# A change to a kernel

A Trainium2 kernel in raw Bass. Each change is traced through the code before it is run; then its result is given, and at the end why.

## The inputs

From the reference program:

~~~python
D_MODEL = 1024
BATCH = 1
SEQ = 256
DEPTH = 1
PLE_DIM = 256
D_POOL = 512
POOL_WINDOWS = (2, 4, 8, 16)
N_POOL_GROUPS = len(POOL_WINDOWS)
POOL_GROUP = D_POOL // N_POOL_GROUPS
D_ATTN = D_MODEL - D_POOL
N_HEADS = 8
HEAD_DIM = D_ATTN // N_HEADS
MOBA_BLOCK = 256
MOBA_TOPK = 3
Q_CHUNK = 32
NUM_BUCKETS = 32
MAX_DISTANCE = 128
D_FF = 2816
CONV_WIDTH = 3
EPS = 1e-6
D_IN = D_POOL + 3 * D_ATTN
DEPTH_2 = 2
N_MEM = 256
N_MIXERS = 3
HEAD_DIM_2 = 64
MIX_HEADS = 12
MIX_WIDTH = MIX_HEADS * HEAD_DIM_2
XA_HEADS = 4
XA_WIDTH = XA_HEADS * HEAD_DIM_2
OUT_IN = MIX_WIDTH + XA_WIDTH
ROPE_THETA = 500000.0
ROT_DIM = HEAD_DIM_2 // 4
LN_EPS = 1e-5
RMS_EPS = 1e-6
DEEPNORM_ALPHA = (2.0 * DEPTH_2) ** 0.25
DEEPNORM_BETA = (8.0 * DEPTH_2) ** -0.25
NSA_KV_HEADS = 4
NSA_GROUP = MIX_HEADS // NSA_KV_HEADS
NSA_KV_WIDTH = NSA_KV_HEADS * HEAD_DIM_2
CMP_LEN = 32
CMP_STRIDE = 16
CMP_HIDDEN = 128
SEL_BLOCK = 64
SEL_TOPK = 16
WINDOW = 512
NSA_QBLOCK = 32
MLA_Q_RANK = 256
def setup_inputs(seed=0):
    out = dict(first_inputs(seed))
    for name, value in second_inputs(seed + 1).items():
        if name != "x":
            out[name + "_2"] = value
    return out
def setup_inputs(seed=0):
    import zlib
    import numpy as np
    out = dict(_drawn_inputs(seed))
    spreads = {}
    factors = {'conv_b': 3.584,
     'nsa_cmp_pe_2': 6.227,
     'mla_q_norm_2': 8.0,
     'mla_kv_norm_2': 8.0,
     'moe_b_grp_2': 6.314,
     'moe_b_exp_2': 8.0}
    for name, (base, spread) in spreads.items():
        noise = np.random.default_rng([zlib.crc32(name.encode()), seed]).standard_normal(out[name].shape)
        drawn = base * np.exp(spread * noise) if base else spread * noise
        out[name] = __import__('jax').numpy.asarray(drawn.astype(out[name].dtype))
    for name, factor in factors.items():
        out[name] = (out[name] * factor).astype(out[name].dtype)
    return out
~~~

## The kernel

This version passes the check below. Parts that the changes do not touch are left out, as marked.

~~~python
from contextlib import ExitStack
import numpy as np
import concourse.bass as bass
from concourse import mybir
F32 = mybir.dt.float32
F32R = mybir.dt.float32r
I32 = mybir.dt.int32
ALU = mybir.AluOpType
ACT = mybir.ActivationFunctionType
AX = mybir.AxisListType
T, D = 256, 1024
KC = 8
BIG = 1.0e30
DFF = 2816
NJ = DFF // 128
# ... lines 16 to 30 left out
def constants():
    ident = np.eye(128, dtype=np.float32)
# ... lines 33 to 58 left out
    return np.ascontiguousarray(np.concatenate(
        [ident, causal, np.ascontiguousarray(cok).reshape(128, 30), row,
         1024.0 * ident - (p < np.arange(128)[None, :]).astype(np.float32), np.ones((128, 128), np.float32),
         np.broadcast_to(-np.arange(CAP, dtype=np.float32), (128, CAP)),
         p - np.broadcast_to(CAP * (np.arange(32) // 4 % 4), (128, 32))], axis=1), np.float32), onehot
C_ID, C_MASK, C_COK, C_INV, C_CNT, C_RANK, C_UP, C_ONE, C_IOTA, C_TOK = 0, 128, 384, 414, 438, 502, 506, 634, 762, 794
C_ALL = C_TOK + 32
BLOCKS = [("g", 0), ("u", 0)]
for _p in range(1, 8):
# ... lines 68 to 74 stand in the diff
        self.fills, self.drains, self.at, self.turn, self.size = [0] * 8, [0] * 8, {}, 0, {}
        self.turn_side = 0
    def plan(self, stage, n, banks, own=True):
        self.size[stage] = n
        for i in range(n):
            b = banks[i % len(banks)]
            self.at[stage, i] = (b, self.fills[b], self.drains[b])
            self.fills[b] += own
            self.drains[b] += 1
    def work(self, stage, n, own=True):
# ... lines 85 to 94 left out
    def full(self, stage, i):
        b, f, _ = self.at[stage, i]
        return self.full_sem[b], f + 1
    def sem_full(self, stage, i):
        return self.full_sem[self.at[stage, i][0]]
    def sem_empty(self, stage, i):
        return self.evac_sem[self.at[stage, i][0]]
# ... lines 102 to 109 left out
class Own:
    def __init__(self, sem):
        self.sem, self.n = sem, 0
    def step(self, ins):
        self.n += 1
        ins.then_inc(self.sem, 1)
# ... lines 116 to 121 left out
def build(nc, ins, out, const, onehot, scratch):
    ctx = ExitStack()
    with ctx:
        def sb(name, shape, dt=F32):
            return ctx.enter_context(nc.sbuf_tensor(name, shape, dt))
        def sem(name):
            return ctx.enter_context(nc.semaphore(name))
        s_cst, s_mem, s_early, s_small, s_bias, s_p, s_out = (
            sem(f"s_{n}") for n in ("cst", "mem", "early", "small", "bias", "p", "out"))
        s_xin = [sem(f"s_xin{t}") for t in range(2)]
        s_w = [sem(f"s_w{i}") for i in range(3)]
        s_wh = [sem(f"s_wh{i}") for i in range(NHALF)]
        s_g = [sem(f"s_g{i}") for i in range(2)]
        s_cast, s_cut, s_pc = sem("s_cast"), sem("s_cut"), sem("s_pc")
        s_hi = sem("s_hi")
        s_act, s_dve = sem("s_act"), sem("s_dve")
        s_sq, s_ssq = sem("s_sq"), sem("s_ssq")
        s_var, s_rstd = sem("s_var"), sem("s_rstd")
        s_z = sem("s_z")
        s_x = [sem(f"s_x{t}") for t in range(2)]
        s_id = sem("s_id")
        s_gain = sem("s_gain")
        s_first = sem("s_first")
        s_relx, s_angle, s_trig = (
            sem(f"s_{n}") for n in ("relx", "angle", "trig"))
        s_mix = sem("s_mix")
# ... lines 148 to 162 stand in the diff
        B = Banks(psum, [sem(f"s_full{i}") for i in range(8)], [sem(f"s_evac{i}") for i in range(8)])
        slots = []
        for i in range(5):
            if i == 3:
                with ExitStack() as same:
                    pieces = [[same.enter_context(nc.sbuf_tensor(f"{n}{j}", [128, 1024], F32R))
                               for n in ("phi", "plo")] for j in range(4)]
            slots.append(sb(f"w{i}", [128, 4096]))
        x = sb("x", [128, 2, D])
        sb("line_gap", [128, 48])
        with ExitStack() as same:
            hTr, yTr = (same.enter_context(nc.sbuf_tensor(n, [128, KC, T], F32R)) for n in ("hTr", "yTr"))
        hT = sb("hT", [128, KC, T])
        yT = sb("yT", [128, KC, T])
        z = sb("z", [128, 2, D])
        cst = sb("cst", [128, C_ALL])
        colv = sb("colv", [128, 128])
        gain_rows = sb("gain_rows", [128, 2 * D])
        gains = [gain_rows[:, i * D:i * D + D] for i in range(2)]
        with ExitStack() as same:
            h2h, h2l = (same.enter_context(nc.sbuf_tensor(n, [128, NJ, T], F32R)) for n in ("h2h", "h2l"))
        with ExitStack() as same:
            arena_r = same.enter_context(nc.sbuf_tensor("arena_r", [128, 4224], F32R))
        arena = sb("arena", [128, ARENA])
        ring = sb("ring", [128, 5120])
        Pb, Tb = ([ring[:, b + i * 512:b + i * 512 + 512] for i in range(3)] for b in (0, 2048))
        Lb = [ring[:, b:b + 512] for b in (1536, 3584)]
        small = sb("small", [128, 1448])
        spare = sb("spare", [128, 2048])
        with ExitStack() as same:
            one_hots = same.enter_context(nc.sbuf_tensor("one_hots", [128, 2, 4, 2, CAP], F32R))
        mkT = sb("mkT", [128, 2, 2, T])
        with ExitStack() as same:
            hots = same.enter_context(nc.sbuf_tensor("hots", [128, 2, T], F32R))
        mv = sb("mv", [128, 2, 2, T])
        wge = sb("wge", [128, 2, KC, 20])
        bge = sb("bge", [128, 2, 20])
        with ExitStack() as same:
            turn_gate = same.enter_context(nc.sbuf_tensor("turn_gate", [128, 192], F32R))
        w2c = sb("w2c", [128, 2, 64])
        sb("turn_gate_end", [128, 64])
        ident = cst[:, C_ID:C_ID + 128]
# ... lines 205 to 217 left out
        PSC, QN, KN, CW, CB, NROWS = 16, 20, 22, 23, 89, 111
# ... lines 219 to 250 left out
        kcm = [kcp[:, 64:320].rearrange("p (h d) -> p h d", h=4), ar(256).rearrange("p (h d) -> p h d", h=4)]
        xqT = ar(2 * T).rearrange("p (c t) -> p c t", c=2)
        kvX = [ring[:, i * 1280:i * 1280 + 1280].rearrange("p (c t) -> p c t", c=5) for i in range(2)]
# ... lines 254 to 256 left out
        xg = arena[:, 10240:12288].rearrange("p (k s) -> p k s", k=KC)
        yes = [yT[:, 4 * i:4 * i + 4, :].rearrange("p c t -> p (c t)") for i in range(2)]
        y_parts = [yTr[:, 4 * i:4 * i + 4, :].rearrange("p c t -> p (c t)") for i in range(2)]
        slot_half = [[slots[i][:, h * 2048:h * 2048 + 2048] for h in range(2)] for i in range(5)]
# ... lines 261 to 277 stand in the diff
        ckT = ar(T).rearrange("p (c t) -> p c t", c=1)
        hf_ = hT[:, :, :].rearrange("p c t -> p (c t)")
        qks = [[a.rearrange("p (t h d) -> p t h d", t=2, h=4) for a in (ar(768), hf_[:, k * 768:k * 768 + 768])]
# ... lines 281 to 291 left out
        sq, rstd = sm(8), sm(4)
# ... lines 293 to 314 left out
        sgt = ang.rearrange("p k n -> p (k n)").rearrange("p (t n) -> p t n", t=2)
        hs = sm(2)
        hid = sm(120).rearrange("p (k n) -> p k n", k=2)
# ... lines 318 to 406 left out
        def half_number(kind, p, ee, ab):
            return 4 * BLOCKS.index((kind, p)) + 2 * ab + ee
        def expert(p, ee):
            return 4 * (2 * (p % 2) + ee) + p // 2
        def half_source(i, n):
            (kind, p), ab, ee = BLOCKS[n // 4], n // 2 % 2, n % 2
            w = ins[{"g": "moe_w_gate_2", "u": "moe_w_up_2", "d": "moe_w_down_2"}[kind]][i, expert(p, ee)]
            if kind == "d" and p == 7:
                return w[:, ab * 512:(ab + 1) * 512].rearrange("(c p) n -> p c n", p=128)
# ... lines 416 to 430 stand in the diff
        def hidden_rows(p, f):
            if p == 7:
                return slice(f * 128, f * 128 + 128)
            return slice(f // 2 * 256 + f % 2, f // 2 * 256 + 256, 2)
        def gathered(m, hf, b):
            return psum[(4 if m == 0 and hf else 2) + b]
        def tile_by_slots(m, hf, b, c):
            return gathered(m, hf, b)[:, c * 256:c * 256 + 256].rearrange("p (t g r) -> p t g r", t=2, g=4)
# ... lines 439 to 457 stand in the diff
        B.work("h1", 4)
        B.work("u", 2, own=False)
# ... lines 460 to 558 left out
                j.update(J=count, q0=tiles[-1], todo=[(q, s) for q, sp in enumerate(j["S"]) for s in range(sp[2] // 128)])
                tiles.append(tiles[-1] + len(j["S"]))
# ... lines 561 to 569 left out
        def sync_program(e):
# ... lines 571 to 578 left out
            def load(name, wait=True):
                u = name_of[name]
                if wait and u >= 3:
                    e.wait_ge(*consumed(names[u - 3]))
                for dst, src in units[u]["parts"]:
                    e.dma_start(dst(slots[u % 3]), src).then_inc(s_w[u % 3], 16)
            e.dma_start(x[:, 0, :], ins["x"][0, 0:128, :]).then_inc(s_xin[0], 16)
            e.dma_start(x[:, 1, :], ins["x"][0, 128:256, :]).then_inc(s_xin[1], 16)
            e.dma_start(ident, const[:, 0:128]).then_inc(s_id, 16)
# ... lines 588 to 591 left out
            at = 8
            for name, view in (("g_ffn_pre", 8), ("pool_scale", 4), ("mla_q_norm_2", 2),
# ... lines 594 to 599 left out
                e.dma_start(rows[at:at + view, :], src).then_inc(s_early, 16)
# ... lines 601 to 616 left out
            for i in range(2):
                for j in range(2):
                    k, half = slice(4 * j, 4 * j + 4), slice(512 * j, 512 * j + 512)
                    e.dma_start(wge[:, i, k, 0:4], ins["moe_w_grp_2"][i, half, :].rearrange("(p c) n -> p c n", c=NEAR)).then_inc(s_ln, 16)
                    e.dma_start(wge[:, i, k, 4:20], ins["moe_w_exp_2"][i, half, :].rearrange("(p c) n -> p c n", c=NEAR)).then_inc(s_ln, 16)
# ... lines 622 to 629 left out
            for name in names[names.index("mv0"):names.index("up2") + 1]:
                load(name)
            e.wait_ge(*B.full("h2a", 1))
            e.wait_ge(*B.full("h2b", 1))
            e.dma_start(pin, ins["p"][0, 0].rearrange("(t p) d -> p t d", p=128)).then_inc(s_p, 16)
            for i in range(2):
                for w, name in enumerate(("ln_g_2", "ln_b_2")):
                    e.dma_start(lncols[:, i, w, :].rearrange("p (j c) -> p j c", c=NEAR),
                                ins[name][i, 0].rearrange("(j p c) -> p j c", p=128, c=NEAR)).then_inc(s_ln, 16)
            for name in names[names.index("up3"):names.index("oa1") + 1]:
# ... lines 640 to 649 stand in the diff
                    if i == 0 and n == 1:
                        e.wait_ge(*B.full("qt", 2))
                    elif i == 0 and n == 2:
# ... lines 653 to 659 stand in the diff
                    elif i == 1 and n == 5:
                        e.wait_ge(*B.full("mt5", 1))
                    if n == 5:
# ... lines 663 to 673 stand in the diff
                n = e.value_load(most_i, min_val=0, max_val=T)
                before[i] = nc.cur_bb
# ... lines 676 to 690 stand in the diff
            for name in ("uq", "ukv", "ob1"):
                load(name)
            expert_loads(1, ("uq", "ukv", "ob1"), ())
            e.wait_ge(s_x[0], 7)
            e.dma_start(out[0, 0:128, :], x[:, 0, :]).then_inc(s_out, 16)
            for hf in range(2):
                e.wait_ge(s_x[1], 7 + hf)
                e.dma_start(out[0, 128:256, hf * 512:hf * 512 + 512], x[:, 1, hf * 512:hf * 512 + 512]).then_inc(s_out, 16)
            e.wait_ge(s_out, 48)
            e.br("end_sp")
            for i in range(2):
# ... lines 702 to 708 stand in the diff
                        e.wait_ge(s["uf"], 8 * p + 8)
                    expert_half(i, n)
                if after:
                    e.wait_ge(s["dn"], 16)
                    for name in after:
                        load(name, False)
                e.br(f"rest{i}_sp")
            nc.switch_bb("end_sp", before[1])
        def tensor_program(e):
# ... lines 718 to 756 left out
            def mem_v(i):
                e.wait_ge(*loaded(f"mv{i}"))
                wv = memory_weights(f"mv{i}")
                for t in range(2):
# ... lines 761 to 764 left out
                    ins_.then_inc(B.sem_full(f"mv{i}", t))
# ... lines 766 to 1083 left out
            e.wait_ge(s_rope, 6)
# ... lines 1085 to 1091 left out
            def experts(i):
                s = s_m[i]
                e.wait_ge(B.evac_sem[4], settled[f"moe{i}"][4])
                for t, hf in ((0, 0), (0, 1), (1, 0), (1, 1)):
# ... lines 1096 to 1101 left out
                    ins_.then_inc(B.sem_full(f"xr{i}{t}", hf))
                for t in range(2):
                    bk = claim(f"lg{i}{t}", 0)
                    for hf in range(2):
                        e.wait_ge(*B.empty(f"xr{i}{t}", hf))
# ... lines 1107 to 1139 left out
            def few_tokens(i, s):
                def gather(m, hf):
                    if m == 0:
                        e.wait_ge(s_pos, i + 1)
                        e.wait_ge(s_xh, 4 * i + 2 * hf + 2)
                    elif hf == 0:
# ... lines 1146 to 1149 left out
                        e.wait_ge(s["xa"], 2 * m + 1)
                        e.wait_ge(s["xb"], 2 * m + 1)
                    for b in range(2):
# ... lines 1153 to 1159 stand in the diff
                    for t in range(2):
                        e.matmul(psum[4 + 2 * t + hf][:, :], ident_r, res_parts[part][:, t, hf * 512:hf * 512 + 512],
                                 start=False, stop=False)
                def project(kind, p, bank):
                    if kind == "g" and p:
                        e.wait_ge(s["bb"], p)
                        e.wait_ge(s["gv"], 2 * p)
                    for ab in range(2):
                        if kind == "u" and p == 7 and ab:
                            e.wait_ge(s["rh"], 3)
                            for hf in range(2):
                                residual(0, hf)
                        e.wait_ge(s["xa"], 2 * (p // 2) + ab + 1)
                        e.wait_ge(s["xb"], 2 * (p // 2) + ab + 1)
                        for ee in range(2):
                            e.wait_ge(*half_loaded(i, half_number(kind, p, ee, ab)))
                        for c in range(4):
                            for ee in range(2):
                                k = 4 * ab + c
                                o = p % 2 * 128 + ee * 64
                                ins_ = e.matmul(bank[64 * ee:64 * ee + 64, :], xg[:, k, o:o + 64],
                                                half_view(i, kind, p, ee, ab)[:, c, :], start=(k == 0), stop=(k == 7))
                        ins_.then_inc(s["wf"])
                def slots_of(p):
                    e.wait_ge(s["sl"], p + 1)
                    e.wait_ge(s["gp"], 1)
# ... lines 1186 to 1191 left out
                def down(p):
# ... lines 1193 to 1195 left out
                    for part in range(2):
                        for ee in range(2):
                            e.wait_ge(*half_loaded(i, half_number("d", p, ee, part)))
# ... lines 1199 to 1207 left out
                        ins_.then_inc(s["wf"])
# ... lines 1209 to 1224 left out
                for p in range(8):
# ... lines 1226 to 1242 left out
                    for f in range(4):
                        ins_ = e.transpose(psum[1][:, f * 128:f * 128 + 128], middle[:, hidden_rows(p, f)], ident)
                    ins_.then_inc(s["tf"])
                e.wait_ge(s["rl"], 2)
                residual(1, 0)
# ... lines 1248 to 1255 stand in the diff
                    ins_.then_inc(s["xa"])
                e.wait_ge(s["xb"], 4)
                e.wait_ge(s_gate, i + 1)
                for t in range(2):
                    ins_ = e.transpose(psum[0][0:16, t * 128:t * 128 + 128], gate[:, t, :], ident)
                ins_.then_inc(s["gp"])
                def down(ex):
                    for hf in range(2):
                        e.wait_ge(*half_loaded(i, half_number("d", ex // 2, ex % 2, hf)))
# ... lines 1265 to 1272 left out
                    ins_.then_inc(s["dn"])
                for ex in range(16):
                    p, ee = ex // 2, ex % 2
                    for kind in "gu":
                        for ab in range(2):
                            e.wait_ge(*half_loaded(i, half_number(kind, p, ee, ab)))
                    if ex:
                        e.wait_ge(s["y0"], ex)
                    else:
                        e.wait_ge(s["mo"], 1)
                    o = expert(p, ee)
                    e.matmul(psum[0][:, 0:256], ident[0:16, o:o + 1].broadcast_to([16, 128]), gT[0:16, :],
                             start=True, stop=True).then_inc(s["gp"])
                    for f in range(4):
                        n = 4 * ex + f
                        bk = psum[1 + n % 3]
                        if n >= 3:
                            e.wait_ge(s["uv"], n - 2)
# ... lines 1291 to 1295 left out
                        ins_.then_inc(s["uf"])
# ... lines 1297 to 1302 left out
            for t in range(2):
                e.wait_ge(s_x[t], 5)
# ... lines 1305 to 1329 left out
            def project(n):
                part, kind = n // 2, n % 2
# ... lines 1332 to 1341 left out
            def turn_heads(n):
                part, kind = n // 2, n % 2
# ... lines 1344 to 1377 left out
        def vector_program(e):
# ... lines 1379 to 1405 left out
            def turned_low(stage, i0, t, dst):
                for c in range(2):
                    at = (slice(None), slice(4 * c, 4 * c + 4), slice(t * 128, t * 128 + 128))
# ... lines 1409 to 1425 left out
            def add_stats(stage, i, t, hf, full):
                half = slice(hf * 512, hf * 512 + 512)
# ... lines 1428 to 1449 left out
            def rope(x1, x2, k, lo, hi_, heads, tmp, p=128):
# ... lines 1451 to 1522 left out
            def gained_low(c, t):
                e.wait_ge(s_hi, hi.next())
                for q in range(4):
                    kc, at = 4 * c + q, slice(t * 128, t * 128 + 128)
# ... lines 1527 to 1648 left out
            def gated(t, hf):
                half = slice(hf * 512, hf * 512 + 512)
# ... lines 1651 to 1754 left out
            def mixed(stage, i, p0, ahead):
# ... lines 1756 to 1762 left out
                for t in range(2):
                    add_stats(stage, 2 + t, t, 1, (s_pc, 2 * p0 + (16 if t else 9)))
                    rooted.append(variance(t))
                    e.tensor_scalar(x[:, t, :], z[:, t, :], mvv[:, t, 0:1], None, ALU.subtract).then_inc(s_x[t])
# ... lines 1767 to 1774 left out
            def experts(i):
                s = s_m[i]
                oh4 = ohg.unsqueeze(3).broadcast_to([128, 2, 4, 4])
                for t in range(2):
                    e.wait_ge(*B.full(f"lg{i}{t}", 0))
# ... lines 1780 to 1797 left out
                e.wait_ge(*B.full(f"cn{i}", 0))
# ... lines 1799 to 1803 left out
                e.wait_ge(*B.full(f"ct{i}", 0))
# ... lines 1805 to 1810 left out
                places(0).then_inc(s_pos)
# ... lines 1812 to 1824 left out
            def places(m):
# ... lines 1826 to 1830 left out
            def gates(i):
# ... lines 1832 to 1842 left out
                own.step(e.tensor_tensor(m1, m1, gs, ALU.mult))
                settle()
# ... lines 1845 to 1861 stand in the diff
                settle()
            def spread_gains(i):
# ... lines 1864 to 1868 left out
            def finish_summed(i, s):
# ... lines 1870 to 1876 left out
                for t in range(2):
# ... lines 1878 to 1883 left out
                    for hf in range(2):
                        half = slice(hf * 512, hf * 512 + 512)
# ... lines 1886 to 1898 left out
            def few_tokens(i, s):
# ... lines 1900 to 1908 left out
                def keep(m, hf):
                    e.wait_ge(s["ga"], 4 * m + 2 * hf + 2)
                    if m:
                        e.wait_ge(s["wf"], block_done("u", 2 * m - 1))
# ... lines 1913 to 1936 left out
                ins_.then_inc(s["gp"])
                for p in range(8):
                    if p:
                        keep_slots(p)
                        if p in (1, 3, 5):
                            e.wait_ge(s["ga"], 4 * (p // 2) + 4)
                            places(p // 2 + 1).then_inc(s["pl"])
                        keep_down(p - 1)
                    if p == 7:
                        for t in range(2):
                            e.wait_ge(s["rh"], t + 1)
# ... lines 1948 to 1950 left out
                    e.wait_ge(s["wf"], block_done("u", p))
                    e.tensor_tensor(middle, middle, psum[1][:, :], ALU.mult).then_inc(s["hm"])
                    if p == 0:
                        keep_slots(0)
                    if p in (1, 3, 5):
# ... lines 1956 to 1970 stand in the diff
                        k = b // 2 * 4 + q
                        ins_ = e.tensor_scalar(xT_all[:, k, b % 2 * 128:b % 2 * 128 + 128], psum[4 + b][:, q * 128:q * 128 + 128],
                                               lncols[:, i, 0, k:k + 1], lncols[:, i, 1, k:k + 1], ALU.mult, ALU.add)
                    ins_.then_inc(s["xb"])
                e.wait_ge(s["gp"], 1)
                e.tensor_copy(gT[0:16, :], psum[0][0:16, 0:256]).then_inc(s["mo"])
                for n in range(64):
# ... lines 1978 to 1985 stand in the diff
            for t in range(2):
                turned_low("x4", 2 * t, t, (hTr, yTr))
# ... lines 1988 to 2001 left out
            for t in range(2):
                rope(pm[:, t, 384:400], pm[:, t, 400:416], t, 8, 24, [], tr).then_inc(s_mrope)
                e.wait_ge(s_mrope, t + 1)
            e.wait_ge(*B.full("cq", 0))
# ... lines 2006 to 2012 left out
            def project(n):
                part, kind = n // 2, n % 2
# ... lines 2015 to 2017 left out
                if part == 2:
                    e.wait_ge(*B.full("mt0", 1))
# ... lines 2020 to 2025 left out
            def turned_heads(n):
                part, kind = n // 2, n % 2
# ... lines 2028 to 2055 left out
        def scalar_program(e):
# ... lines 2057 to 2060 left out
            def evac(stage, i, dst, src, scale=None, full=None):
                e.wait_ge(*(full or B.full(stage, i)))
# ... lines 2063 to 2072 left out
            def turned_high(stage, i0, t, dst):
                for c in range(2):
                    at = (slice(None), slice(4 * c, 4 * c + 4), slice(t * 128, t * 128 + 128))
# ... lines 2076 to 2184 left out
            for u in range(NJ // 2):
                p0 = first_piece(f"up{u}")
                cast(p0 + 4, p0 + 8)
                for c, j in enumerate((2 * u, 2 * u + 1)):
# ... lines 2189 to 2191 left out
                    e.activation(cbs[j % 3], B.ap("up", j)[:, 0:256], ACT.Identity, bias=colv[:, CB + j:CB + j + 1],
                                 scale=colv[:, CW + 2 * NJ + j:CW + 2 * NJ + j + 1]).then_inc(s_cv1)
# ... lines 2194 to 2234 left out
            def hidden(kv):
                e.wait_ge(*B.full(f"ch{kv}", 0))
# ... lines 2237 to 2239 left out
                e.activation(hid[:, kv, :], b[:, 0:60], ACT.Silu, bias=hs[:, kv:kv + 1]).then_inc(B.sem_empty(f"ch{kv}", 0))
# ... lines 2241 to 2244 left out
            for kv in range(2):
                X = kvX[kv]
                for c in range(0, 5, 2):
                    i = 3 * kv + c // 2
                    m, lo = min(2, 5 - c), 1 if c == 0 else 0
                    e.wait_ge(*B.full("kc", i))
# ... lines 2251 to 2269 left out
            e.activation(sgt, pjB[:, :, 2304 - PJ_B:2340 - PJ_B], ACT.Sigmoid).then_inc(s_sgt)
# ... lines 2271 to 2273 left out
            for t in range(2):
                e.wait_ge(s_csx, t + 1)
                e.activation(pc3[t], pc3[t], ACT.Exp).then_inc(s_cse)
# ... lines 2277 to 2282 left out
            def experts(i):
                s = s_m[i]
                for t in range(2):
                    for c in range(2):
                        evac(f"xr{i}{t}", c, xT[:, 4 * c:4 * c + 4, t * 128:t * 128 + 128],
# ... lines 2288 to 2298 stand in the diff
                e.br_cond(n <= CAP, f"few{i}_act", f"many{i}_act")
                nc.switch_bb(f"few{i}_act", before[i])
                few_tokens(i, s)
# ... lines 2302 to 2305 left out
            def few_tokens(i, s):
                def keep(m, hf):
                    e.wait_ge(s["ga"], 4 * m + 2 * hf + 1)
                    if m:
                        e.wait_ge(s["wf"], block_done("u", 2 * m - 1))
# ... lines 2311 to 2315 left out
                def keep_down(p):
                    e.wait_ge(s["gv"], 2 * p + 2)
                    for hf in range(2):
                        e.wait_ge(s["wf"], block_done("d", p) - (p == 7 and hf == 0))
# ... lines 2320 to 2326 left out
                for p in range(8):
                    e.wait_ge(s["wf"], block_done("g", p))
                    if p:
                        e.wait_ge(s["tf"], p)
                    e.activation(middle, psum[0][:, :], ACT.Silu).then_inc(s["sl"])
                    if p == 7:
                        e.wait_ge(s["rs"], 1)
                        for t in range(2):
                            e.mul(res_parts[0][:, t, :], x[:, t, :], ALPHA).then_inc(s["rh"])
                        e.copy(ident_r, ident).then_inc(s["rh"])
                    if p:
                        keep_down(p - 1)
                    if p in (1, 3, 5):
                        for hf in range(2):
                            keep(p // 2 + 1, hf)
                    e.wait_ge(s["tf"], p + 1)
                    if p:
                        e.wait_ge(s["wf"], block_done("d", p - 1))
                    e.copy(turned, psum[1][:, :]).then_inc(s["ht"])
# ... lines 2346 to 2349 left out
            def many_tokens(i, s):
                exponentials(i)
                for ex in range(16):
                    e.wait_ge(s["gp"], ex + 2)
                    if ex >= 2:
                        e.wait_ge(s["pl"], 4 * ex - 4)
                    e.copy(gbcs[ex % 2], psum[0][:, 0:256]).then_inc(s["y0"])
                    for f in range(4):
                        n = 4 * ex + f
                        e.wait_ge(s["uf"], n + 1)
                        if n >= 3:
                            e.wait_ge(s["pl"], n - 2)
                        e.activation(tms[n % 3], psum[1 + n % 3][:, 0:256], ACT.Silu).then_inc(s["ua"])
# ... lines 2363 to 2382 left out
            def project(n):
                part, kind = n // 2, n % 2
                qk = qks[kind][part % 2]
                if part == 2:
                    e.wait_ge(*B.full(f"mt{n - 4}", 1))
# ... lines 2388 to 2390 left out
                for t in range(2):
                    e.wait_ge(*B.full(f"mp{n}", t))
                    b4 = B.ap(f"mp{n}", t)[:, :].rearrange("p (h d) -> p h d", h=4)
                    e.copy(qk[:, t, :, 0:64], b4[:, :, 0:64])
                    e.copy(vm[:, t, 4 * part:4 * part + 4, :], b4[:, :, 64:128]).then_inc(B.sem_empty(f"mp{n}", t))
            def turned_heads(n):
                part, kind = n // 2, n % 2
# ... lines 2398 to 2421 left out
        def pool_program(e):
# ... lines 2423 to 2490 left out
            e.wait_ge(s_x[1], 2)
            e.wait_ge(*B.empty("pe", 0))
            for kv in range(2):
# ... lines 2494 to 2497 left out
                e.tensor_copy(X[:, 4, 0:32:2], peT[:, kv * 16:kv * 16 + 16]).then_inc(s_kcz)
                e.drain()
                e.memset(X[64:128, 0:4, T - 1:T], 0.0).then_inc(s_kcz)
            e.drain()
            e.memset(kcB, 0.0).then_inc(s_kcz)
            e.drain()
            e.memset(hs, 0.0).then_inc(s_kcz)
            for t in range(2):
                e.wait_ge(s_x[t], 3)
            for a in (0, 320):
                e.drain()
                e.memset(kcp[:, a:a + 64], 0.0).then_inc(s_kcz)
            attention(1)
            for t in range(2):
                inverse_root(rstd[:, t:t + 1])
            def experts(i):
                s = s_m[i]
                e.wait_ge(s_most, i + 1)
                n = e.value_load(most_i, min_val=0, max_val=T)
                at_branch[i] = root.n
# ... lines 2518 to 2524 stand in the diff
                e.drain()
                e.sem_inc(s_join, 1)
# ... lines 2527 to 2533 left out
            for part in range(3):
                for t in range(2):
                    if part == 2:
                        e.wait_ge(*B.full("mt1", 1))
# ... lines 2538 to 2545 left out
            for i in range(2):
# ... lines 2547 to 2549 left out
                for n64 in range(64):
                    ex, f = n64 // 4, n64 % 4
                    e.wait_ge(s["uv"], n64 + 1)
                    e.wait_ge(s["y0"], ex + 1)
                    if ex >= 2:
                        e.wait_ge(s["dn"], ex - 1)
# ... lines 2556 to 2596 left out
        return nc.dram_tensor(name, a.shape, _mybir.dt.from_np(a.dtype), kind="ExternalInput").ap()
# ... lines 2598 to 2606 left out
~~~

## The check

Each version is built for the chip and then run in the instruction-level simulator with its race detector on. The run must end, and the outputs must be finite and agree with the reference within bounds. A version can fail by a data race, a semaphore race, a deadlock, NaN or inf, wrong values, a read of memory that it has not written, or a refusal by the build. The simulator fills memory that was never written with NaN and refuses most reads of bytes that still belong to an earlier tile.

## Change 1, to the kernel above

~~~diff
--- before.py
+++ after.py
@@ -68,7 +68,8 @@
     BLOCKS += [("g", _p), ("d", _p - 1), ("u", _p)]
 BLOCKS.append(("d", 7))
 NEAR = 4
-NHALF = 19
+NHALF = 21
+ONCE = ((9, 19), (11, 19))
 class Banks:
     def __init__(self, psum, full, evac):
         self.psum, self.full_sem, self.evac_sem = psum, full, evac
@@ -148,15 +149,15 @@
         s_s, s_mx, s_ex, s_nm, s_pv = (sem(f"s_{n}") for n in ("s", "mx", "ex", "nm", "pv"))
         s_cv1, s_cv2, s_gl, s_h2h, s_h2 = (sem(f"s_{n}") for n in ("cv1", "cv2", "gl", "h2h", "h2"))
         s_rc = sem("s_rc")
-        s_kcz, s_rope, s_sgt, s_kcm, s_hid, s_kcr, s_cse, s_csx, s_pcn = (
-            sem(f"s_{n}") for n in ("kcz", "rope", "sgt", "kcm", "hid", "kcr", "cse", "csx", "pcn"))
+        s_kcz, s_rope, s_sgt, s_kcr, s_cse, s_csx, s_pcn = (
+            sem(f"s_{n}") for n in ("kcz", "rope", "sgt", "kcr", "cse", "csx", "pcn"))
         s_msq, s_mnorm, s_mrope, s_qr, s_kp = (sem(f"s_{n}") for n in ("msq", "mnorm", "mrope", "qr", "kp"))
         s_xh = sem("s_xh")
         s_ln, s_gp, s_r = sem("s_ln"), sem("s_gp"), sem("s_r")
         s_sel, s_gx, s_gw, s_gate, s_most, s_pos, s_join = (
             sem(f"s_{n}") for n in ("sel", "gx", "gw", "gate", "most", "pos", "join"))
         MOE = ("wf", "ga", "tf", "wb", "sc", "xa", "sl", "y0", "ht", "rs", "xb", "hm", "y1", "bb", "pl", "rh",
-               "uf", "ua", "uv", "gp", "mo", "dn", "yx",
+               "uf", "ua", "uv", "gp", "mo", "dn",
                "rl", "gv")
         s_m = [{n: sem(f"s_{n}{i}") for n in MOE} for i in range(2)]
         psum = [ctx.enter_context(nc.psum_tensor(f"ps{i}", [128, 512], F32)) for i in range(8)]
@@ -261,17 +262,18 @@
         low_half = [arena[:, a:a + 2048] for a in (0, 2048)]
         late_half = [arena[:, a:a + 2048] for a in (4096, 6144, 8192)] + [ring[:, 1024:3072]]
         last_half = slot_half[2] + slot_half[3] + slot_half[4]
-        last_half += [hT[:, :, :].rearrange("p c t -> p (c t)"), ring[:, 3072:5120]]
-        halves = [[spare[:, :], low_half[0]] + slot_half[0] + [low_half[1]] + late_half + slot_half[1] + last_half,
-                  [spare[:, :]] + slot_half[0] + slot_half[1] + low_half + late_half + last_half]
+        last_half += [hT[:, :, :].rearrange("p c t -> p (c t)"), z[:, :, :].rearrange("p t d -> p (t d)"), ring[:, 3072:5120]]
+        once_half = [gain_rows[:, :]]
+        halves = [[spare[:, :], low_half[0]] + slot_half[0] + [low_half[1]] + late_half + once_half + slot_half[1] + last_half,
+                  [spare[:, :]] + slot_half[0] + slot_half[1] + low_half + late_half + once_half + last_half]
         xT = ring[:, 3072:5120].rearrange("p (c t) -> p c t", c=KC)
         turned, middle = ring[:, 0:512], ring[:, 512:1024]
         res_parts = [arena_r[:, a:a + 2 * D].rearrange("p (t d) -> p t d", t=2) for a in (0, 2 * D)]
         ident_r = arena_r[:, 4 * D:4 * D + 128]
-        xT_all = z[:, :, :].rearrange("p t d -> p (t d)").rearrange("p (c t) -> p c t", c=KC)
-        gbcs = [gain_rows[:, i * 256:i * 256 + 256] for i in range(2)]
-        gT = gain_rows[:, 512:768]
-        tms = [gain_rows[:, 768 + i * 256:1024 + i * 256] for i in range(3)]
+        xT_all = arena[:, 10240:12288].rearrange("p (c t) -> p c t", c=KC)
+        gbcs = [mv[:, 0, i, :] for i in range(2)]
+        gT = ring[:, 768:1024]
+        tms = [ring[:, i * 256:i * 256 + 256] for i in range(3)]
         ar_at[0] = 0
         pm = ar(2 * 672).rearrange("p (t n) -> p t n", t=2)
         cqT = ar(2 * T).rearrange("p (c t) -> p c t", c=2)
@@ -416,15 +418,11 @@
             if kind == "d":
                 return w[ab * 256:(ab + 1) * 256, :].rearrange("(p c) n -> p (c n)", c=2)
             return w[ab * 512:(ab + 1) * 512, :].rearrange("(j p c) n -> p j (c n)", p=128, c=NEAR)
-        def by_rows(a):
-            return a.rearrange("q (m c) -> q c m", c=NEAR)
-        def as_rows(a):
-            return a.rearrange("q (c m) -> q c m", c=NEAR)
         def projected(t, c, n):
             return pjA[:, t, c * 512:c * 512 + n] if c < 3 else pjB[:, t, c * 512 - PJ_B:c * 512 - PJ_B + n]
-        def x_block(t, k, of):
-            at = (k % NEAR * (KC // NEAR) + k // NEAR) * 128
-            return of[:, t, at:at + 128]
+        def x_block(t, k):
+            hf, q = k // NEAR, k % NEAR
+            return x[:, t, 512 * hf + q:512 * hf + 512:NEAR]
         def logit_block(i, k):
             at = (i * KC + k) * 20 - LOGITS_AT[i]
             return wge[:, :, :, :].rearrange("p i k n -> p (i k n)")[:, at:at + 128]
@@ -439,19 +437,29 @@
         def slots_by_tile(k):
             return xg[:, k, :].rearrange("p (g t r) -> p t g r", g=4, t=2)
         def half_view(i, kind, p, ee, ab):
-            a = halves[i][half_number(kind, p, ee, ab) % NHALF]
+            a = halves[i][home(i, half_number(kind, p, ee, ab))]
             return a.rearrange("p (c n) -> p c n", n=1024 if kind == "d" and p < 7 else 512)
         def down_view(i, p, ee, f, hf):
             if p == 7:
                 return half_view(i, "d", p, ee, hf)[:, f, :]
             return half_view(i, "d", p, ee, f // 2)[:, f % 2, hf * 512:hf * 512 + 512]
+        def home(i, n):
+            if n < NHALF:
+                return n
+            often = [h for h in range(NHALF) if h not in ONCE[i]]
+            return often[(n - NHALF) % len(often)]
+        def guests(i, h):
+            return [n for n in range(96) if home(i, n) == h]
+        def half_before(i, n):
+            return max(m for m in guests(i, home(i, n)) if m < n)
         def half_loaded(i, n):
-            loads = sum(1 for m in range(96) if m % NHALF == n % NHALF)
-            return s_wh[n % NHALF], 16 * (i * loads + n // NHALF + 1)
+            h = home(i, n)
+            earlier = sum(len(guests(k, h)) for k in range(i))
+            return s_wh[h], 16 * (earlier + guests(i, h).index(n) + 1)
         def half_done(n):
             return 2 * (n // 4) + n % 4 // 2 + 1
         def last_use(*places):
-            return max(half_done(n) for n in range(96 - NHALF, 96) if n % NHALF in places)
+            return max(half_done(guests(0, h)[-1]) for h in places)
         def block_done(kind, p):
             return 2 * BLOCKS.index((kind, p)) + 2
         B.plan("g0", 1, [5])
@@ -640,10 +648,10 @@
                 load(name)
             def expert_half(i, n):
                 src = half_source(i, n)
-                dst = halves[i][n % NHALF]
+                dst = halves[i][home(i, n)]
                 if len(src.shape) == 3:
                     dst = dst.rearrange("p (j n) -> p j n", j=src.shape[1])
-                e.dma_start(dst, src).then_inc(s_wh[n % NHALF], 16)
+                e.dma_start(dst, src).then_inc(s_wh[home(i, n)], 16)
             def expert_loads(i, held, after):
                 s = s_m[i]
                 for n in range(NHALF):
@@ -653,7 +661,7 @@
                         e.wait_ge(*consumed(held[0]))
                     elif i == 0 and n == 4:
                         e.wait_ge(*B.full("pt", 5))
-                    elif i == 0 and n == 9:
+                    elif i == 0 and n == 10:
                         e.wait_ge(*consumed(held[1]))
                     elif i == 1 and n in (1, 3):
                         e.wait_ge(*consumed(held[n // 2]))
@@ -663,11 +671,15 @@
                         e.wait_ge(s_pv, (40, 72)[i])
                     elif n == 8:
                         e.wait_ge(s_pv, (48, 80)[i])
-                    elif n == 11:
+                    elif n == 12:
                         e.wait_ge(*consumed(held[2]))
-                    elif n == 13:
+                    elif n == 14:
                         e.wait_ge(s_pc, 2 * units[name_of[held[2]]]["pieces"][1])
-                    elif n == 18:
+                    elif n == 19:
+                        e.wait_ge(*B.full(f"xr{i}1", 1))
+                        for t in range(2):
+                            e.wait_ge(s_x[t], 4 + 2 * i)
+                    elif n == 20:
                         e.wait_ge(*B.full(f"lg{i}1", 0))
                     expert_half(i, n)
                 e.wait_ge(s_most, i + 1)
@@ -676,15 +688,15 @@
                 e.br_cond(n <= CAP, f"few{i}_sp", f"many{i}_sp")
                 nc.switch_bb(f"few{i}_sp", before[i])
                 for n in range(NHALF, 96):
-                    e.wait_ge(s["wf"], half_done(n - NHALF))
+                    e.wait_ge(s["wf"], half_done(half_before(i, n)))
                     expert_half(i, n)
                 if after:
-                    e.wait_ge(s["wf"], last_use(11, 12))
-                    load(after[2], False)
                     e.wait_ge(s["wf"], last_use(2, 3))
                     load(after[0], False)
-                    e.wait_ge(s["wf"], last_use(9, 10))
+                    e.wait_ge(s["wf"], last_use(10, 11))
                     load(after[1], False)
+                    e.wait_ge(s["wf"], last_use(12, 13))
+                    load(after[2], False)
                 e.br(f"rest{i}_sp")
                 nc.switch_bb(f"rest{i}_sp", before[i])
             expert_loads(0, ("n5", "oa0", "oa1"), ("m0", "m1", "ob0"))
@@ -702,7 +714,7 @@
                 nc.switch_bb(f"many{i}_sp", before[i])
                 s, after = s_m[i], (("m0", "m1", "ob0"), ())[i]
                 for n in range(NHALF, 96):
-                    kind, p = BLOCKS[(n - NHALF) // 4]
+                    kind, p = BLOCKS[half_before(i, n) // 4]
                     if kind == "d":
                         e.wait_ge(s["dn"], 2 * p + 2)
                     else:
@@ -1153,7 +1165,7 @@
                         for c in range(2):
                             for t in range(2):
                                 o = c * 256 + t * 128
-                                ins_ = e.transpose(gathered(m, hf, b)[:, o:o + 128], x_block(t, 4 * hf + 2 * b + c, z),
+                                ins_ = e.transpose(gathered(m, hf, b)[:, o:o + 128], x_block(t, 4 * hf + 2 * b + c),
                                                    one_hots[:, t, :, t, :].bitcast(F32))
                         ins_.then_inc(s["ga"])
                 def residual(part, hf):
@@ -1248,8 +1260,8 @@
                 down(7)
                 scatter(7)
             def many_tokens(i, s):
+                e.wait_ge(s_xh, 4 * i + 4)
                 for b in range(4):
-                    e.wait_ge(s["yx"], b % 2 + 1)
                     for q in range(4):
                         ins_ = e.transpose(psum[4 + b][:, q * 128:q * 128 + 128],
                                            x[:, b % 2, b // 2 * 512 + q:b // 2 * 512 + 512:NEAR], ident)
@@ -1845,17 +1857,13 @@
                 own.step(e.reciprocal(m2, m1))
                 settle()
                 e.tensor_tensor(gate, gate, m2.unsqueeze(2).broadcast_to([128, 2, 16]), ALU.mult).then_inc(s_gate)
-            def residual(i, scale):
+            def residual(i):
                 e.wait_ge(s_r, 32 * (i + 1))
                 for w in range(2):
                     own.step(e.stream_shuffle(z[:, w, :], z[:, w, :], [0] * 32))
                 settle()
                 for t in range(2):
-                    if scale:
-                        ins_ = e.scalar_tensor_tensor(x[:, t, :], x[:, t, :], rstd[:, t:t + 1], z[:, 0, :], ALU.mult, ALU.mult)
-                    else:
-                        ins_ = e.tensor_tensor(x[:, t, :], x[:, t, :], z[:, 0, :], ALU.mult)
-                    own.step(ins_)
+                    own.step(e.tensor_tensor(x[:, t, :], x[:, t, :], z[:, 0, :], ALU.mult))
                 settle()
                 for t in range(2):
                     own.step(e.tensor_tensor(x[:, t, :], x[:, t, :], z[:, 1, :], ALU.add))
@@ -1956,15 +1964,12 @@
                         for hf in range(2):
                             keep(p // 2 + 1, hf)
                     if p == 6:
-                        residual(i, True)
+                        residual(i)
                         e.sem_inc(s["rs"], 1)
                         spread_gains(i)
                 keep_down(7)
             def many_tokens(i, s):
                 gates(i)
-                e.wait_ge(s_xh, 4 * i + 4)
-                for t in range(2):
-                    e.tensor_scalar(x[:, t, :], x[:, t, :], rstd[:, t:t + 1], None, ALU.mult).then_inc(s["yx"])
                 for b in range(4):
                     e.wait_ge(s["xa"], b + 1)
                     for q in range(4):
@@ -1978,8 +1983,7 @@
                     e.wait_ge(s["ua"], n + 1)
                     tm = tms[n % 3]
                     e.tensor_tensor(tm, tm, psum[1 + n % 3][:, 256:512], ALU.mult).then_inc(s["uv"])
-                e.wait_ge(s["yx"], 2)
-                residual(i, False)
+                residual(i)
                 spread_gains(i)
             experts(0)
             p0 = first_piece("m0")
@@ -2288,11 +2292,11 @@
                              B.ap(f"xr{i}{t}", c)[:, :].rearrange("p (c t) -> p c t", c=4))
                 for j in range(2):
                     for t in range(2):
-                        m, half = slice(128 * j, 128 * j + 128), x[:, t, 512 * j:512 * j + 512]
+                        half = x[:, t, 512 * j:512 * j + 512]
                         if j == 0:
                             e.wait_ge(s_x[t], 4 + 2 * i)
                             e.wait_ge(s_rstd, 9 + 6 * i + t)
-                        e.mul(as_rows(z[:, t, :])[:, :, m], by_rows(half), rstd[:, t:t + 1]).then_inc(s_xh)
+                        e.mul(half, half, rstd[:, t:t + 1]).then_inc(s_xh)
                 e.wait_ge(s_most, i + 1)
                 n = e.value_load(most_i, min_val=0, max_val=T)
                 before[i] = nc.cur_bb
@@ -2518,7 +2522,7 @@
                 before[i] = nc.cur_bb
                 e.br_cond(n <= CAP, f"few{i}_pool", f"many{i}_pool")
                 nc.switch_bb(f"few{i}_pool", before[i])
-                e.wait_ge(s["ga"], 16)
+                e.wait_ge(s["wf"], max(half_done(n) for n in ONCE[i]))
                 norm_gains(i)
                 for t in range(2):
                     inverse_root(rstd[:, t:t + 1])
~~~

### Trace

1. The hunks in order.
- `NHALF` 19→21, new `ONCE = ((9, 19), (11, 19))`.
- Semaphores `s_kcm`, `s_hid` and both `yx` go; two `s_wh` come.
- `halves` gains `z` and `gain_rows`; `xT_all` moves to arena 10240:12288, `gbcs` to `mv[:, 0]`, `gT` and `tms` to ring 0:1024.
- `x_block` reads `x` at stride 4.
- `home`, `guests` and `half_before` replace the modulus; `half_loaded` and `last_use` follow.
- `expert_loads` waits are renumbered, with a new one at n=19; refill waits and tail loads change.
- The gather reads `x`; `many_tokens` on PE waits on `s_xh`.
- DVE `residual` loses its scale; the DVE scaling and `yx` go.
- ACT scales `x` in place; Pool waits on `wf` instead of `ga` 16.

2. Does each list have 21 places, with `ONCE` naming the right ones? For i=0: spare 0, low 1, slot0 2-3, low 4, late 5-8, gain_rows 9, slot1 10-11, slot2 12-13, slot3 14-15, slot4 16-17, hT 18, z 19, ring 3072 20. For i=1: spare 0, slot0 1-2, slot1 3-4, low 5-6, late 7-10, gain_rows 11, then the same from 12. Both `ONCE` pairs are gain_rows and z. Each is 2048 columns, matching a half.

3. `home` by hand, i=0: `often` has 19 entries. n=21→0, n=29→8, n=30→10, n=38→18, n=39→20, n=40→0, n=95→index 17, place 18. `half_before` gives 0, 8, 10, 18, 20, 21 for the first six. It never gives 9 or 19, so those places are filled once. `half_loaded` for n=40: guests of 0 are 0, 21, 40, 59, 78, index 2, value 48. For i=1, n=0 it is 16·(5+1)=96, matching five fills before. Place 9 had one fill in i=0, so its first in i=1 waits for 32. The counts are consistent. Successive fills on one `s_wh` are separated by consumption of the earlier half, which respects the warning about two DMAs in flight on one semaphore.

4. Tail loads: `last_use(2, 3)` has last guests 80 and 81, so `wf` 41. `last_use(10, 11)` has 87 and 88: 44 and 45, so 45. `last_use(12, 13)` has 89 and 90: 45 and 46, so 46. Places 2-3, 10-11 and 12-13 are slots 0, 1 and 2, the homes of m0, m1 and ob0. The thresholds ascend.

5. Could a refill deadlock? The lag is 19 to 21 halves, about five blocks. In the many path the worst pair is d_p's last half, n=12p+15, whose predecessor is around 12p-4, in g_p; that wait is `uf` 8p+8 and needs g_p, d_{p-1} and u_p, all loaded before d_p. u_p's last half 12p+7 depends on around 12p-12, in d_{p-2}, done before pair p. No cycle.

6. Is z free at n=19? The printed `mixed` reads z in `e.tensor_scalar(x[:, t, :], z[:, t, :], ...).then_inc(s_x[t])`, and the sync queue waits for `s_x[t]` at 4+2i for both t. ACT no longer writes z. After that the half is read at block u1, `half_done(19)` = 2·4+1+1 = 10.

7. Is gain_rows free at n=9 or 11? For i=0 the queue has already passed `s_pv` 48 at n=8, in second-layer attention, after the first layer's row gains. For i=1 it passed `mt5` at n=5, which descends from `s_x` 5, the result of the first expert normalisation. Remaining users of gain_rows are in lines left out; nothing printed contradicts this.

8. Pool in the few path: `e.wait_ge(s["wf"], max(half_done(n) for n in ONCE[i]))` is max(5, 10)=10 or max(6, 10)=10. `norm_gains` supplies the rows that `residual` and `spread_gains` take from z and gain_rows. Both once-halves have then landed and been multiplied. The old `ga` 16 protected gather reads of z, which no longer exist.

9. Then what protects x from `residual`, now that gathers read x? DVE reaches it at p == 6. At p == 5 it ran `keep(3, hf)`, whose wait is `4 * m + 2 * hf + 2` = 16 for hf=1. All gather reads are finished. ACT's scaling is also behind that, because the gather waits for `s_xh` at 4i+2hf+2.

10. Does ACT's in-place multiply overtake a reader of x? It follows four `evac` calls, each waiting for an `xr` bank's transposes; these read z, but they come after PE's earlier reads of x, so those reads are done, and PE's next reads of x wait for `s_xh`. The write of x is covered by `s_x[t]`, and rstd by `s_rstd`. j=0 covers columns 0:512 for both t, giving `s_xh` 2; j=1 gives 4. The hf=0 gather needs only the first.

11. Is the layout preserved? Before, block k sat at (k%4·2 + k//4)·128 of z and held feature 512·(k//4)+4m+k%4. Now `x[:, t, 512 * hf + q:512 * hf + 512:NEAR]` names 128 elements at the same features: k=5 gives 513, 517, ..., 1021. The operand is fp32 with a free-dimension step, legal for PE. `residual` multiplied rstd in; x already carries it now, so the scale is applied exactly once.

12. Many path: PE waits for `s_xh` 4i+4 before reading x. Does dropping `yx` expose banks 4-7? The `xr` evacuations precede `s_xh` on ACT; DVE's `cn` and `ct` reads come before or near `s_most`, and their banks and the exact increment are left out. DVE writes `xT_all` after `xa`, and its residual on x follows all four `xa` waits, so transposes and scaling are ordered ahead of it.

13. New homes in the many path: ring 0:1024 is the few path's `turned` and `middle`, outside both ring halves (1024:3072 and 3072:5120). tms end at 768 and gT takes 768:1024. `mv[:, 0]` is the 512 columns that `hots` overlays, already reusable in experts. Arena 10240:12288 is `xg`, beyond the last late half at 10240. Disjoint from every half. The many path's hidden buffers are used in lines left out.

14. gT is written before `mo`, which PE awaits before the first gp matmul; ACT's gbcs write follows `gp`, so no unwritten read appears. The removed `s_kcm` and `s_hid` have no printed use. Semaphores: plus 2, minus 2, minus 2.

15. Weighing: no fault is established. The riskiest new access is DVE's residual write to x against the gather reads, closed by `keep(3, 1)` waiting for `ga` 16. What remains are unseen users of gain_rows and of the many-path buffers. The forecast is a pass.

Verdict before the run: it passes the check (chance of passing: 80 in 100).

### Result

The version failed with a data race.

~~~text
RaceCondition: Single-core race (core 0)
WRITE(arena_r) without proper synchronization with prior op WRITE(arena) that updates s_wh7 to 160, but this WRITE only waited on s_wh7 >= 144. The prior op is SDMA packets on HWDGE queue of SP (qSPDynamicHW) engines 0,1,2,3,4,5,6,7,8,9,10,11,12,13,14,15 (#287 on engine 0).
Prior Instruction I-572 :  SP DMACopy wait:S[s_wf1]>=34 out=[dt.float32@arena_set+4096:[[12296, 128], [1, 2048]]] in=[dt.float32@in_moe_w_down_2_set+12058624:[[2048, 128], [1, 2048]]] queue=qSPDynamicHW mode=Copy oob_is_err=True cce_op=AluOpType.bypass single_packet=False ant_dge_precooked=True  update:S[s_wh7]+=16
Current Instruction I-13848 : ACT TensorCopy out=[dt.float32r@arena_r_set+4096:[[4224, 128], [1, 128]]] in=[dt.float32@cst_set:[[826, 128], [1, 128]]]  update:S[s_rh1]++1
~~~

## Trying a fix

The message names a DMA write to `arena` column 4096 that brings `s_wh7` to 160, and ACT's `ident_r` copy, which had waited only for 144. In layer 1, place 7 is `late_half[0]`, 4096:6144; `ident_r` is 4096:4224. With `NHALF = 21` and `home`, its guests are 7, 28, 47, 66, 85; layer 0's five fills make 85 the tenth, 160. Half 85 is d6, done at `wf` 43, but ACT has waited only for g7, 42. The old modulus ended there with 83, g7. A repair must put the copy behind d6. `keep_down(6)` already waits for `wf` 44, so the block belongs after it. `res_parts[1]` now lies over half 84, also d6; moving the two multiplies as well lets `rh` cover DVE's likely write there.

~~~diff
--- before.py
+++ after.py
@@ -2334,4 +2334,6 @@
                         e.wait_ge(s["tf"], p)
                     e.activation(middle, psum[0][:, :], ACT.Silu).then_inc(s["sl"])
+                    if p:
+                        keep_down(p - 1)
                     if p == 7:
                         e.wait_ge(s["rs"], 1)
@@ -2339,6 +2341,4 @@
                             e.mul(res_parts[0][:, t, :], x[:, t, :], ALPHA).then_inc(s["rh"])
                         e.copy(ident_r, ident).then_inc(s["rh"])
-                    if p:
-                        keep_down(p - 1)
                     if p in (1, 3, 5):
                         for hf in range(2):
~~~

PE waits for half 85 before d6 and raises `wf` after reading it, so ACT's wait for 44 orders the copy behind both the DMA and its reader. The new risk is a cycle: PE waits for `rh` 3 only in u7, after d6, and `gv` 14 was already required before g7, so none shows. All counts stay. Left-out lines of `keep_down`, or a later race hidden by this one, remain possible. Chance of passing: 85 in 100.

The patched version passed the check.

The patched version passes, though it was not run on a chip. It cures the fault: the `ident_r` copy now stands behind `keep_down(6)` and so behind d6. The try's "must put the copy behind d6" asks more than the rule: half 85 is read by `wf` 43, so a wait for 43 before the copy would do (not run). The two multiplies wait longer than their own bytes need, and their overlap with d6 is given up. That they shield DVE's write to `res_parts[1]` rests on left-out lines.

## Why change 1 failed

An engine's write into bytes shared with another engine's DMA needs a wait that covers that DMA and the other engines' readers of what it brought. The rule comes from the code and the message. Before the change ACT's wait for g7 was enough by itself, because the last tenant was consumed in g7. A chip can be harmed: the Trainium skill, in "Trainium Architecture — The Big Picture", calls unsynchronised concurrent access to the same memory a real hazard. Weights may overwrite the identity, or the copy may spoil d6's weights (not run).

The trace in hindsight. No step visited `ident_r = arena_r[:, 4 * D:4 * D + 128]` or its ACT copy. Step 3 recounted the new homes and concluded "The counts are consistent", which is true for loads and refills. It did not ask whether others that share those bytes still had a sufficient wait. Step 13 checked the new many-path buffers against the halves, but not the unchanged few-path views that overlap them.

The sum had to be done for each layer. Layer 0 would not have shown the fault: there arena 4096 is place 5, whose last guest is 83 under the new map, and `half_done(83)` = 42.

Step 15 is therefore wrong to leave only unseen users of gain_rows and of the many-path buffers as open: the conflicting view, its copy and the ACT wait on `wf` for g7 before it are all printed. The refill and tail-load arithmetic of steps 3 and 4 recounts correctly.

To carry over. When a rotation of weight buffers changes its length or its order, recompute for each layer the last tenant of every place that another view, changed or not, also overlays, and compare its completion count with the waits, direct or through another engine, before that view's first write.
